# A change to a kernel

A Trainium2 kernel in Tile. Each change is traced through the code before it is run; then its result is given, and at the end why.

## The inputs

From the reference program:

~~~python
D_MODEL = 1024
BATCH = 1
SEQ = 256
DEPTH = 1
N_MIXERS = 3
N_MEM = 256
MIX_WIDTH = (3 * D_MODEL) // 4
XATTN_HEADS = 4
XATTN_WIDTH = D_MODEL - MIX_WIDTH
XATTN_HEAD_DIM = XATTN_WIDTH // XATTN_HEADS
CAT_WIDTH = MIX_WIDTH + XATTN_WIDTH
S5_GROUP = 16
S5_GROUPS = MIX_WIDTH // S5_GROUP
S5_STATE = 64
S5_DT_MIN = 1e-3
S5_DT_MAX = 1e-1
S5_IN = MIX_WIDTH
ML_HEADS = 4
ML_QK = MIX_WIDTH // 2
ML_DQK = ML_QK // ML_HEADS
ML_DV = MIX_WIDTH // ML_HEADS
ML_CONV = 4
ML_CHUNK = 64
ML_IN = 2 * ML_QK + 2 * MIX_WIDTH + 2 * ML_HEADS
RET_HEADS = 4
RET_QK = MIX_WIDTH // 2
RET_DQK = RET_QK // RET_HEADS
RET_DV = MIX_WIDTH // RET_HEADS
RET_CHUNK = 128
RET_IN = 2 * RET_QK + 2 * MIX_WIDTH
ROPE_BASE = 10000.0
N_EXPERTS = 32
TOP_K = 4
D_EXPERT = D_MODEL
SWIGLU_LIMIT = 7.0
SWIGLU_ALPHA = 1.702
MOE_BLOCK = 256
DEEPNORM_ALPHA = (2.0 * DEPTH) ** 0.25
DEEPNORM_BETA = (8.0 * DEPTH) ** -0.25
LN_EPS = 1e-5
kernel_name = 'hybrid_s5_mlstm_retention_moe_deepnorm'
~~~

The reference program's inputs, by name, type and shape:

~~~text
x: float32 [1, 256, 1024]
mem: float32 [1, 256, 1024]
positions: int32 [1, 256]
mem_w_k: float32 [1024, 256]
mem_w_v: float32 [1024, 256]
l0_w_in: float32 [1024, 1024]
l0_s5_a_re: float32 [48, 64]
l0_s5_a_im: float32 [48, 64]
l0_s5_log_dt: float32 [48]
l0_s5_b_re: float32 [48, 64, 16]
l0_s5_b_im: float32 [48, 64, 16]
l0_s5_c_re: float32 [48, 16, 64]
l0_s5_c_im: float32 [48, 16, 64]
l0_s5_d: float32 [768]
l0_s5_w_glu: float32 [768, 768]
l0_s5_b_glu: float32 [768]
l1_w_in: float32 [1024, 2568]
l1_ml_conv_q: float32 [4, 384]
l1_ml_conv_k: float32 [4, 384]
l1_ml_b_i: float32 [4]
l1_ml_b_f: float32 [4]
l1_ml_norm_g: float32 [768]
l2_w_in: float32 [1024, 2560]
l2_ret_norm_g: float32 [768]
l3_w_in: float32 [1024, 1024]
l3_s5_a_re: float32 [48, 64]
l3_s5_a_im: float32 [48, 64]
l3_s5_log_dt: float32 [48]
l3_s5_b_re: float32 [48, 64, 16]
l3_s5_b_im: float32 [48, 64, 16]
l3_s5_c_re: float32 [48, 16, 64]
l3_s5_c_im: float32 [48, 16, 64]
l3_s5_d: float32 [768]
l3_s5_w_glu: float32 [768, 768]
l3_s5_b_glu: float32 [768]
w_out: float32 [1, 1024, 1024]
ln1_g: float32 [1, 1024]
ln1_b: float32 [1, 1024]
ln2_g: float32 [1, 1024]
ln2_b: float32 [1, 1024]
router_w: float32 [1, 1024, 32]
router_b: float32 [1, 32]
exp_w_gu: float32 [1, 32, 1024, 2048]
exp_b_gu: float32 [1, 32, 2048]
exp_w_down: float32 [1, 32, 1024, 1024]
exp_b_down: float32 [1, 32, 1024]
~~~

## The kernel

This version passes the check below. Parts that the changes do not touch are left out, as marked.

~~~python
import math
from contextlib import ExitStack
import concourse.bass as bass
import concourse.tile as tile
from concourse import mybir
from concourse.masks import make_identity
from concourse._compat import with_exitstack
F32 = mybir.dt.float32
I32 = mybir.dt.int32
U32 = mybir.dt.uint32
AF = mybir.ActivationFunctionType
ALU = mybir.AluOpType
AX = mybir.AxisListType
P = 128
D = 1024
NT = 256
KT = D // P
MIX = 768
NG, NS, NH = 48, 64, 16
Q, NC = 8, 32
NE = 32
CAP = 64
ALPHA = 2.0 ** 0.25
LN_EPS = 1e-5
MISS = 8192.0
NBIG = 22
# ... lines 27 to 32 left out
RND = 12582912.0
# ... lines 34 to 64 left out
    dbg=lambda name, ap: None,
):
    nc = tc.nc
    V, S, PE, G, SP = nc.vector, nc.scalar, nc.tensor, nc.gpsimd, nc.sync
    keep = ctx.enter_context(tc.tile_pool(name="keep", bufs=1))
    big = ctx.enter_context(tc.tile_pool(name="big", bufs=NBIG))
    psum = ctx.enter_context(tc.tile_pool(name="psum", bufs=8, space=bass.MemoryType.PSUM))
    dram = ctx.enter_context(tc.tile_pool(name="dram", bufs=1, space=bass.MemoryType.DRAM))
    pre = ExitStack()
    prep = pre.enter_context(tc.tile_pool(name="pre", bufs=1))
    def big_tile(name):
        return big.tile([P, 2048], F32, tag="big", name=name)
    def bank(name):
        return psum.tile([P, 512], F32, tag="ps", name=name)
    def small(name, shape=(P, NG), dt=F32):
        return prep.tile(list(shape), dt, tag=name, name=name)
    def keep_t(name, shape, dt=F32):
        return keep.tile(list(shape), dt, tag=name, name=name)
    last_of = {}
    def pin(ins):
        key = (ins.ins.engine, id(nc.cur_bb.bb))
        if key in last_of:
            tc.add_manual_dep(
                ins.ins, last_of[key],
                mybir.DependencyInfo(mybir.DependencyClass.NoSync, mybir.DependencyReason.DATA), reason="order",
            )
        last_of[key] = ins.ins.name
        return ins
    class Ordered:
        def __init__(self, eng):
            self.eng = eng
        def __getattr__(self, name):
            f = getattr(self.eng, name)
            return f if name == "dma_start" else lambda *a, **k: pin(f(*a, **k))
    S = Ordered(S)
    V = Ordered(V)
    def mm(o, lhsT, rhs, start, stop, shared=False):
        pin(PE.matmul(o, lhsT, rhs, start=start, stop=stop, skip_group_check=shared))
    def tr(o, in_, idn=None):
        pin(PE.transpose(o, in_, ident if idn is None else idn))
    def tt(o, x0, x1, op, eng=None):
        return (eng or V).tensor_tensor(out=o, in0=x0, in1=x1, op=op)
    def ts(o, x0, s1, op0, s2=None, op1=ALU.bypass, eng=None):
        return (eng or V).tensor_scalar(out=o, in0=x0, scalar1=s1, scalar2=s2, op0=op0, op1=op1)
    def stt(o, x0, s, x1, op0, op1):
        return V.scalar_tensor_tensor(out=o, in0=x0, scalar=s, in1=x1, op0=op0, op1=op1)
    ones = keep_t("ones", (P, P))
    V.memset(ones, 1.0)
    ident = keep_t("ident", (P, P))
    make_identity(nc, ident)
    def busy(n):
        ps = bank("busy") if n else None
        for _ in range(n):
            mm(ps[:, 0:P], ones, ones, True, True)
# ... lines 119 to 128 left out
    x_sb = big_tile("x_sb").rearrange("p (i d) -> p i d", i=2)
# ... lines 130 to 164 left out
    for hf, eng in ((0, V.tensor_copy), (1, S.copy)):
# ... lines 166 to 184 left out
    dbg("@xT", None)
    def transposed(name, src):
        t = big_tile(name).rearrange("p (k n) -> p k n", k=KT)
        for i in range(2):
            for k4 in range(2):
                ps = bank(f"{name}{i}{k4}")
                for k in range(4):
                    kt = 4 * k4 + k
                    tr(ps[:, P * k : P * k + P], src[:, i, kt * P : (kt + 1) * P])
                S.copy(t[:, 4 * k4 : 4 * k4 + 4, i * P : (i + 1) * P], ps.rearrange("p (k n) -> p k n", k=4))
        return t
# ... lines 196 to 214 left out
    def together(*chains):
        chains = list(chains)
        while chains:
            chains = [c for c in chains if next(c, chains) is not chains]
    dt, mag, tmp = small("dt"), small("mag"), small("tmp")
    den, num, co_re, co_im = small("den"), small("num"), small("co_re"), small("co_im")
    def denominator():
        yield tt(den, lam_re, lam_re, ALU.mult)
        yield tt(tmp, lam_im, lam_im, ALU.mult)
        yield tt(den, den, tmp, ALU.add)
        yield V.reciprocal(den, den)
    together(dve_exp(dt, par[:, 2, :], "ea"), denominator())
    ang, kf, r1, r2, sgn = small("ang"), small("kf"), small("r1"), small("r2"), small("sgn")
    sn, cs, kh, dl = small("sn"), small("cs"), small("kh"), small("dl")
    def series(o, coef, last):
        yield ts(o, r2, coef[-1], ALU.mult)
        for ck in coef[-2:0:-1]:
            yield stt(o, o, ck, r2, ALU.add, ALU.mult)
        yield stt(o, o, coef[0], last, ALU.add, ALU.mult)
# ... lines 234 to 244 left out
        for _ in range(6):
# ... lines 246 to 252 left out
    def sign():
        for _ in range(3):
            yield
        yield ts(kh, kf, 0.5, ALU.mult, RND, ALU.add)
        yield ts(kh, kh, RND, ALU.subtract, -2.0, ALU.mult)
        yield tt(kh, kh, kf, ALU.add)
        yield tt(kh, kh, kh, ALU.mult)
        yield ts(sgn, kh, -2.0, ALU.mult, 1.0, ALU.add)
    def magnitude():
        yield tt(dl, dt, lam_re, ALU.mult)
        yield from dve_exp(mag, dl, "eb")
    together(angle(), sign(), magnitude())
    def cmul(o_re, o_im, x_re, x_im, y_re, y_im, t1, t2):
        tt(t1, x_re, y_re, ALU.mult)
        tt(t2, x_im, y_im, ALU.mult)
        tt(o_re, t1, t2, ALU.subtract)
        tt(t1, x_re, y_im, ALU.mult)
        tt(t2, x_im, y_re, ALU.mult)
        tt(o_im, t1, t2, ALU.add)
# ... lines 272 to 286 left out
    for n in (1, 2, 4):
        top = [apw[:, k, n : n + 1, :].to_broadcast([P, n, NG]) for k in range(2)]
        cmul(
            apw[:, 0, n + 1 : 2 * n + 1, :], apw[:, 1, n + 1 : 2 * n + 1, :],
            apw[:, 0, 1 : n + 1, :], apw[:, 1, 1 : n + 1, :], top[0], top[1], t1[:, 0:n, :], t2[:, 0:n, :],
        )
    tab = [bank("tab0")[:, 0 : (Q + 1) * NG], bank("tab1")[:, 0 : (Q + 1) * NG]]
    S.copy(tab[0], apw[:, 0].rearrange("p k g -> p (k g)"))
    S.mul(tab[1], apw[:, 1].rearrange("p k g -> p (k g)"), sga)
    tab = [t.rearrange("p (k g) -> p g k", g=NG) for t in tab]
    ca, cb = mats(
        "cab", lambda h: rawc[:, h].rearrange("g q p -> g (q p)"),
        lambda o, v: S.mul(o, v, sgc), lambda o, v, pq: S.mul(o, v, sgc[pq]),
    )
    ca_pad = pad[1]
    G.memset(ca_pad[:, 768:784], 0.0)
    bbt = big_tile("bbt")
    bba, bbb = (bbt[:, 768 * k : 768 * k + 768].rearrange("p (g h) -> p g h", h=NH) for k in range(2))
    tt(bba, ba, co_re.unsqueeze(2).to_broadcast([P, NG, NH]), ALU.mult)
    tt(ba, bb_, co_im.unsqueeze(2).to_broadcast([P, NG, NH]), ALU.mult)
    tt(bba, bba, ba, ALU.add)
    for q in range(2):
        S.copy(bbb[64 * q : 64 * q + 64], bba[64 - 64 * q : P - 64 * q])
    dbg("apw", apw)
    dbg("@M1A", None)
    ptmp = [big_tile(f"ptmp{k}") for k in range(2)]
    def power(name, j, k0, m):
        gs = slice(16 * j, 16 * j + 16)
        o = big_tile(name)
        for dst, mat, tb in ((o, m[0], tab[0]), (ptmp[j % 2], m[1], tab[1])):
            tt(
                dst.rearrange("p (g k h) -> p g k h", g=16, k=Q),
                mat[:, gs, :].unsqueeze(2).to_broadcast([P, 16, Q, NH]),
                tb[:, gs, k0 : k0 + Q].unsqueeze(3).to_broadcast([P, 16, Q, NH]), ALU.mult,
            )
        tt(o, o, ptmp[j % 2], ALU.add, G)
        return [o[:, P * g : P * g + P] for g in range(16)]
    m1p = sum((power(f"m1p{j}", j, 0, (bba, bbb)) for j in range(3)), [])
    dbg("@LD", None)
# ... lines 326 to 331 left out
    for kt in range(KT):
        for q in range(6):
            mm(
                ups[q // 2][:, NT * (q % 2) : NT * (q % 2) + NT], win[kt][:, P * q : P * q + P], xT[:, kt, :],
                kt == 0 and q % 2 == 0, kt == KT - 1, True,
            )
    ut = big_tile("ut")[:, 0:1536].rearrange("p (q s c) -> p q s c", q=6, s=Q)
    for b in range(3):
        S.copy(
            ut[:, 2 * b : 2 * b + 2].rearrange("p q s c -> p q c s"),
            ups[b].rearrange("p (q c s) -> p q c s", q=2, s=Q),
        )
    ud = dram.tile([MIX, NT], F32, tag="ud", name="ud")
# ... lines 345 to 354 left out
    def proj(name, o, lhs_of, rhs_of):
        ps = bank(name)
        for q in range(2):
            for kt in range(KT):
                mm(ps[:, NT * q : NT * q + NT], lhs_of(q, kt), rhs_of(q, kt), kt == 0, kt == KT - 1)
        S.copy(o, ps.rearrange("p (q n) -> p q n", q=2))
    proj("qps", xqT, lambda q, kt: win[kt][:, MIX + P * q : MIX + P * q + P], lambda q, kt: xT[:, kt, :])
    dbg("@M1B", None)
    m1t = []
    for j in range(3):
        t = big_tile(f"m1t{j}")
        for g4 in range(4):
            ps = bank(f"m1tp{j}{g4}")
            for n in range(4):
                tr(ps[:, P * n : P * n + P], m1p[16 * j + 4 * g4 + n])
            S.copy(t[:, 512 * g4 : 512 * g4 + 512], ps)
        m1t += [t[:, P * g : P * g + P] for g in range(16)]
    dbg("@W", None)
# ... lines 373 to 376 left out
    for a in range(2):
        pa = slice(64 * a, 64 * a + 64)
        for o, src in ((cv[pa, 0], cs), (cv[pa, 1], sn), (mv_[pa], mag)):
            G.tensor_copy(o, src[pa].rearrange("p (r a) -> p a r", a=2)[:, a])
    e_, f_ = small("e_", (P, 2, 24)), small("f_", (P, 2, 24))
    r8 = small("r8", (P, 24, NC))
# ... lines 383 to 388 left out
    def cmul4(o_re, o_im, x_re, x_im, y_re, y_im, t):
        yield tt(t[0], x_re, y_re, ALU.mult)
        yield tt(t[1], x_im, y_im, ALU.mult)
        yield tt(t[2], x_re, y_im, ALU.mult)
        yield tt(t[3], x_im, y_re, ALU.mult)
        yield tt(o_re, t[0], t[1], ALU.subtract)
        yield tt(o_im, t[2], t[3], ALU.add)
    def sq(o, i_):
        return cmul4(o[:, 0], o[:, 1], i_[:, 0], i_[:, 1], i_[:, 0], i_[:, 1], s4)
    for o, i_ in ((e_, cv), (f_, e_), (e_, f_)):
        together(sq(o, i_))
# ... lines 400 to 402 left out
    while n < NC:
        b_ = [cur[:, q].unsqueeze(2).to_broadcast([P, 24, n]) for q in range(2)]
        together(
            cmul4(
                wre[:, :, n : 2 * n], wim[:, :, n : 2 * n], wre[:, :, 0:n], wim[:, :, 0:n], b_[0], b_[1],
                [u[:, :, 0:n] for u in us],
            ),
            sq(nxt, cur) if 2 * n < NC else iter(()),
        )
        n, cur, nxt = 2 * n, nxt, cur
    for _ in range(3):
        tt(mv_, mv_, mv_, ALU.mult)
    G.tensor_copy(r8, mv_.unsqueeze(2).to_broadcast([P, 24, NC]))
    G.memset(r8[:, :, 0], 0.0)
    dbg("@K", None)
# ... lines 418 to 421 left out
    for b in range(3):
        ps = bank(f"kb{b}")
        for l in range(4):
            for j in range(4):
                g = 12 * j + 4 * b + l
                mm(
                    ps[32 * j : 32 * j + 32, P * l : P * l + P], ca_pad[:, NH * g : NH * g + 2 * NH], m1p[g],
                    l == 0, True, True,
                )
        S.copy(kr[:, b, :], ps)
    for b in range(3):
        ps = bank(f"kc{b}")
        for l in range(4):
            tr(ps[:, P * l : P * l + P], kr[:, b, P * l : P * l + P])
        S.copy(
            k_sb.rearrange("p (j l) h -> p l j h", j=4)[:, 4 * b : 4 * b + 4],
            ps.rearrange("p (l j h) -> p l j h", l=4, j=4)[:, :, :, 0:NH],
# ... lines 439 to 441 left out
    kd = dram.tile([48, row], F32, tag="kd", name="kd")
    SP.dma_start(kd[:, 0 : 7 * 256].rearrange("r (k n) -> r k n", k=7), zt.unsqueeze(1).to_broadcast([48, 7, 256]))
    tj = []
    for j in range(3):
# ... lines 446 to 453 left out
        SP.dma_start(t, bass.AP(tensor=kj.tensor, offset=kj.offset, ap=[[256, Q], [row, NH], [1, 2048]]))
# ... lines 455 to 458 left out
    dbg("@KM", None)
    proj("kps", kT, lambda q, kt: wk[:, kt, P * q : P * q + P], lambda q, kt: memT[:, kt, :])
    wr = keep_t("wr", (P, KT, NE))
    SP.dma_start(wr, router_w[0].rearrange("(k p) n -> p k n", p=P))
    bgu = keep_t("bgu", (2 * NE, D))
    for b in range(2):
        SP.dma_start(bgu[NE * b : NE * b + NE, :], b_gu[0, :, D * b : D * b + D])
    dbg("@SM", None)
    scores = []
    for i in range(2):
        sc = [bank(f"sc{i}{e}") for e in range(2)]
        for h2 in range(2):
            for e in range(2):
                pe = slice(64 * e, 64 * e + 64)
                mm(
                    sc[e][:, NT * h2 : NT * h2 + NT], xqT[pe, h2, i * P : (i + 1) * P], kT[pe, h2, :],
                    True, True, True,
                )
        scores.append(sc)
    dbg("@SIN", None)
    s_in = big_tile("s_in")[:, 0:1536].rearrange("p (l n) -> p l n", l=6)
    for r2 in range(3):
        ps = bank(f"sip{r2}")
        for rr in range(2):
            for a in range(2):
                for j in range(4):
                    gl = 2 * (2 * r2 + rr) + a
                    mm(
                        ps[32 * j : 32 * j + 32, 256 * rr : 256 * rr + 256]
                        .rearrange("p (q a s) -> p a q s", q=2, a=2)[:, a],
                        u_sb[:, 12 * j + gl, :], m1t[12 * j + gl].rearrange("p (q s) -> p q s", q=2),
                        rr == 0 and a == 0, True, True,
                    )
        S.copy(s_in[:, 2 * r2 : 2 * r2 + 2, :], ps.rearrange("p (l n) -> p l n", l=2))
    svt = big_tile("sv")
    sv = [svt[:, 768 * q : 768 * q + 768] for q in range(2)]
    for q in range(2):
        dst = sv[q].rearrange("p (j l c) -> p l j c", j=4, l=6)
        for l0, l1 in ((0, 4), (4, 6)):
            ps = bank(f"stp{q}{l0}")
            for n in range(l1 - l0):
                tr(ps[:, P * n : P * n + P], s_in[:, l0 + n, P * q : P * q + P])
            S.copy(dst[:, l0:l1], ps[:, 0 : P * (l1 - l0)].rearrange("p (l j c) -> p l j c", j=4, c=NC))
    dbg("@M2A", None)
    m2 = sum((power(f"m2{j}", j, 1, (ca, cb)) for j in range(3)), [])
    dbg("@SMb", None)
    prob = big_tile("prob").rearrange("p (i h m) -> p i h m", i=2, h=4)
    for i, sc in enumerate(scores):
        mx, sm = small(f"mx{i}", (P, 4)), small(f"sm{i}", (P, 4))
        for e in range(2):
# ... lines 509 to 513 left out
        for hd in range(4):
            S.activation(
                prob[:, i, hd, :], sc[hd % 2][:, NT * (hd // 2) : NT * (hd // 2) + NT], AF.Exp,
                bias=mx[:, hd : hd + 1], scale=0.125, accum_out=sm[:, hd : hd + 1],
            )
        V.reciprocal(sm, sm)
# ... lines 520 to 527 left out
    r8f = r8.rearrange("p r c -> p (r c)")
    for o, x0, x1, op in ((g_re, s_re, s_im, ALU.add), (g_im, s_im, s_re, ALU.subtract)):
        tt(ta, x0, w_re, ALU.mult)
        tt(tb, x1, w_im, ALU.mult)
        tt(ta, ta, tb, op)
        V.tensor_tensor_scan(out=o, data0=r8f, data1=ta, initial=0.0, op0=ALU.mult, op1=ALU.add)
# ... lines 534 to 536 left out
    def load_wo(k2):
        t = big_tile(f"wo{k2}").rearrange("p (k n) -> p k n", k=2)
        if k2 == 3:
            SP.dma_start(t, w_out[0, MIX:D, :].rearrange("(k p) n -> p k n", p=P))
        elif k2 < 2:
            SP.dma_start(t, ov[0:P, 2 * k2 : 2 * k2 + 2, :])
        else:
            op = ov[P:192].rearrange("r (q e) n -> e r q n", e=2)
            for e in range(2):
                SP.dma_start(t[64 * e : 64 * e + 64], op[e])
        return [t[:, 0, :], t[:, 1, :]]
    wo += load_wo(3)
    dbg("@SC2", None)
# ... lines 550 to 552 left out
    def most(t):
        return t.rearrange("p (r c) -> p r c", c=NC)[:, :, 0 : NC - 1]
    for q, y0, y1, op in ((0, w_re, w_im, ALU.subtract), (1, w_im, w_re, ALU.add)):
        tt(most(ta), most(g_re), most(y0), ALU.mult)
        tt(most(tb), most(g_im), most(y1), ALU.mult)
        for a in range(2):
            pa = slice(64 * a, 64 * a + 64)
            tt(xv[64 * q : 64 * q + 64, a, :, 1:NC], most(ta)[pa], most(tb)[pa], op)
    dbg("@VM", None)
    proj("vmp", vm, lambda q, kt: memT[:, kt, P * q : P * q + P], lambda q, kt: wv[:, kt, :])
    dbg("@LGL", None)
    wgl = []
    gv = w_glu.rearrange("(j r) n -> r j n", r=192)
    for k2 in range(3):
        t = big_tile(f"wgl{k2}")[:, 0:1536].rearrange("p (k n) -> p k n", k=2)
        if k2 < 2:
            SP.dma_start(t, gv[0:P, 2 * k2 : 2 * k2 + 2, :])
        else:
            gp = gv[P:192].rearrange("r (q e) n -> e r q n", e=2)
            for e in range(2):
# ... lines 573 to 577 left out
    for i in range(2):
        for m in range(2):
            ps = bank(f"pTp{i}{m}")
            for hd in range(4):
                tr(ps[:, P * hd : P * hd + P], prob[:, i, hd, m * P : (m + 1) * P])
            S.copy(pT[:, m, :, i * P : (i + 1) * P], ps.rearrange("p (h n) -> p h n", h=4))
    pv = bank("pv")
    for h2 in range(2):
        for m in range(2):
            for e in range(2):
                hd = 2 * h2 + e
                mm(
                    pv[64 * e : 64 * e + 64, NT * h2 : NT * h2 + NT], vm[:, m, 64 * hd : 64 * hd + 64],
                    pT[:, m, hd, :], m == 0 and h2 == 0, m == 1, True,
                )
    S.copy(ymem, pv.rearrange("p (q n) -> p q n", q=2))
    for k2 in range(3):
        wo += load_wo(k2)
# ... lines 596 to 598 left out
    def out_mem(i):
        for hf in range(2):
            for q in range(2):
                mm(yp[i][hf], cat[q][:, i * P : (i + 1) * P], wo[q][:, 512 * hf : 512 * hf + 512], q == 0, False)
    out_mem(1)
    dbg("@Yt", None)
    yb = [bank(f"yb{b}") for b in range(3)]
    def y_out(gl, j):
        return yb[gl // 4][32 * j : 32 * j + 32, P * (gl % 4) : P * (gl % 4) + P]
    for gl in range(12):
        for j in range(4):
            mm(
                y_out(gl, j).rearrange("p (t h) -> p t h", h=NH), u_sb[:, 12 * j + gl, :], tj[12 * j + gl],
                gl % 4 == 0, False, True,
            )
    dbg("@Yx", None)
    for gl in range(12):
        for j in range(4):
            mm(
                y_out(gl, j), xs[:, 12 * j + gl, :], m2[12 * j + gl],
                False, True, True,
            )
    dbg("@GEL", None)
# ... lines 622 to 633 left out
    for t4 in range(2):
        ts_ = slice(4 * t4, 4 * t4 + 4)
        ps = bank(f"yTa{t4}")
        for t in range(4):
            tr(ps[:, P * t : P * t + P], yg[:, 4 * t4 + t, 0:8, :].rearrange("p g h -> p (g h)"))
        (S.copy if t4 else V.tensor_copy)(yT_v[:, ts_, 0:4, :], ps.rearrange("p (t q c) -> p t q c", t=4, q=4))
    for t4 in range(2):
        ts_ = slice(4 * t4, 4 * t4 + 4)
        ps = bank(f"yTb{t4}")
        for t in range(4):
            tr(ps[0:64, P * t : P * t + P], yg[:, 4 * t4 + t, 8:12, :].rearrange("p g h -> p (g h)"))
        for e, eng in ((0, V.tensor_copy), (1, S.copy)):
            eng(
                yT_v[64 * e : 64 * e + 64, ts_, 4:6, :],
                ps[0:64, :].rearrange("p (t q e c) -> p e t q c", t=4, q=2, e=2)[:, e],
            )
    bgp = bank("bgp")
    tr(bgp[:, 0:6], bg6, ident[0:6, 0:6])
    bglu = small("bglu", (P, 6))
    V.tensor_copy(bglu, bgp[:, 0:6])
    tr(bgp[:, 8:24], gl16, ident[0:16, 0:16])
    gcol, wg, rb2 = small("gcol", (P, 16)), keep_t("wg", (P, KT, NE)), keep_t("rb2", (1, NE))
    V.tensor_copy(gcol, bgp[:, 8:24])
    tt(wg, wr, gcol[:, 0:KT].unsqueeze(2).to_broadcast([P, KT, NE]), ALU.mult, G)
    rbp = bank("rbp")
    for kt in range(KT):
        mm(rbp[0:1, 0:NE], gcol[:, KT + kt : KT + kt + 1], wr[:, kt, :], kt == 0, False)
    mm(rbp[0:1, 0:NE], ones[0:1, 0:1], rb, False, True)
    V.tensor_copy(rb2, rbp[0:1, 0:NE])
    ymT = big_tile("ymT")[:, 0:1536].rearrange("p (q n) -> p q n", q=6)
    for mq in range(6):
        ps = bank(f"zp{mq}")
        for kq in range(6):
            if mq < 4:
                mm(ps[:, 0:NT], wgl[kq][:, 192 * mq : 192 * mq + P], yT[:, kq, :], kq == 0, kq == 5)
                continue
            for e in range(2):
                c0 = 192 * (2 * (mq - 4) + e) + P
                mm(ps[64 * e : 64 * e + 64, 0:NT], wgl[kq][:, c0 : c0 + 64], yT[:, kq, :], kq == 0, kq == 5, True)
        S.activation(sgm[:, mq % 2, :], ps[:, 0:NT], AF.Sigmoid, bias=bglu[:, mq : mq + 1], scale=1.0)
        tt(ymT[:, mq, :], yT[:, mq, :], sgm[:, mq % 2, :], ALU.mult)
    dbg("ymT", ymT)
    dbg("@OUT", None)
    x_sb = big_tile("x2").rearrange("p (i d) -> p i d", i=2)
    for i in (1, 0):
        SP.dma_start(x_sb[:, i, :], x[0, i * P : (i + 1) * P, :])
    gb = big_tile("gb").rearrange("p (r n) -> p r n", r=2)
    def spread(o, src):
        for r in range(2):
            for hf in range(2):
                ps = bank(f"{o.name}{r}{hf}")
                mm(ps, ident[0:2, r : r + 1].to_broadcast([2, P]), src[:, 512 * hf : 512 * hf + 512], True, True)
                S.copy(o[:, r, 512 * hf : 512 * hf + 512], ps)
    for r, src in enumerate((ln1_g, ln1_b)):
        SP.dma_start(gb[:, r, :], src.rearrange("o n -> (o n)").partition_broadcast(P))
    def norm_stats(pre_, hf, n):
        st = keep_t(f"st{n}", (P, 2, 6)) if hf == 0 else norm_of[n]
        norm_of[n] = st
        V.bn_stats(st[:, hf, :], pre_[:, 512 * hf : 512 * hf + 512])
    norm_of = {}
    def norm_of_stats(n):
        mv = keep_t(f"mv{n}", (P, 2))
        ve, yv, tv_ = (keep_t(f"{k}{n}", (P, 1)) for k in ("ve", "yv", "tv"))
        sh = keep_t(f"sh{n}", (P, 1), I32)
        V.bn_aggr(mv, norm_of[n])
        ts(ve, mv[:, 1:2], LN_EPS, ALU.add)
        ts(sh, ve.bitcast(I32), 1, ALU.arith_shift_right)
        ts(yv.bitcast(I32), sh, -1.0, ALU.mult, float(0x5F3759DF), ALU.add)
        f = 1.0
        for _ in range(3):
            stt(tv_, yv, ve, yv, ALU.mult, ALU.mult)
            stt(yv, tv_, 3.0 * f * f, yv, ALU.subtract, ALU.mult)
            f = -2.0 * f**3
        ts(yv, yv, 1.0 / f, ALU.mult)
        return mv[:, 0:1], yv
    iota_i, iota_j = small("iota_i", (P, CAP), I32), small("iota_j", (P, NE), I32)
    iota64 = keep_t("iota64", (P, CAP))
    G.iota(iota_i, pattern=[[1, CAP]], base=-int(MISS), channel_multiplier=0)
    G.tensor_copy(iota64, iota_i)
    iota32 = keep_t("iota32", (P, NE))
    G.iota(iota_j, pattern=[[1, NE]], base=0, channel_multiplier=0)
    G.tensor_copy(iota32, iota_j)
    lower = keep_t("lower", (P, P))
    G.affine_select(
        out=lower, in_=ones, compare_op=ALU.is_gt, fill=0.0, base=0, pattern=[[1, P]], channel_multiplier=-1
    )
    h_sb = big_tile("h_sb").rearrange("p (i d) -> p i d", i=2)
    def affine(i, hf, eng):
        hs = slice(512 * hf, 512 * hf + 512)
        tt(h_sb[:, i, hs], x_sb[:, i, hs], gb[:, 0, hs], ALU.mult, eng)
        tt(h_sb[:, i, hs], h_sb[:, i, hs], gb[:, 1, hs], ALU.add, eng)
    cat += [ymT[:, q, :] for q in range(6)]
    for i in range(2):
        for hf in range(2):
            hs = slice(512 * hf, 512 * hf + 512)
            for q in range(2, 8):
                mm(yp[i][hf], cat[q][:, i * P : (i + 1) * P], wo[q][:, hs], False, q == 7)
            stt(x_sb[:, i, hs], x_sb[:, i, hs], ALPHA, yp[i][hf], ALU.mult, ALU.add)
            norm_stats(x_sb[:, i, :], hf, f"a{i}")
        mean, rs = norm_of_stats(f"a{i}")
        for hf in range(2):
            hs = slice(512 * hf, 512 * hf + 512)
            ts(x_sb[:, i, hs], x_sb[:, i, hs], mean, ALU.subtract, rs, ALU.mult)
        affine(i, 0, G)
        if i == 0:
            affine(i, 1, G)
    bdt = big_tile("bd")
    bd = bdt[0:NE, 0:D]
    SP.dma_start(bd, b_down[0])
    dbg("@router", None)
    hT = big_tile("hT").rearrange("p (k n) -> p k n", k=KT)
    lg, m8, ix = keep_t("lg", (P, 2, NE)), keep_t("m8", (P, 2, 8)), keep_t("ix", (P, 2, 8), U32)
    ixf, ex, sm2 = keep_t("ixf", (P, 2, 4)), keep_t("ex", (P, 2, 4)), keep_t("sm2", (P, 2))
    oh4, og4 = (bdt[:, D + NT * k : D + NT * k + NT].rearrange("p (i k e) -> p i k e", i=2, e=NE) for k in (1, 2))
    msk, gate, rk = (keep_t(n, (P, 2, NE)) for n in ("msk", "gate", "rk"))
    def logits(i):
        for k4 in range(2):
            ps = bank(f"hTp{i}{k4}")
            for k in range(4):
                kt = 4 * k4 + k
                tr(ps[:, P * k : P * k + P], x_sb[:, i, kt * P : (kt + 1) * P])
            S.copy(hT[:, 4 * k4 : 4 * k4 + 4, i * P : (i + 1) * P], ps.rearrange("p (k n) -> p k n", k=4))
        ps = bank(f"lgp{i}")
        mm(ps[0:NE, 0:P], rb2, ones[0:1, :], True, False)
        for kt in range(KT):
            mm(ps[0:NE, 0:P], wg[:, kt, :], hT[:, kt, i * P : (i + 1) * P], False, kt == KT - 1)
        lgt = bdt[0:NE, D + 768 + P * i : D + 768 + P * i + P]
        S.copy(lgt, ps[0:NE, 0:P])
        return lgt
    def logits_t(i, lgt):
        ps = bank(f"lgq{i}")
        tr(ps[:, 0:NE], lgt, ident[0:NE, 0:NE])
        return ps[:, 0:NE]
    def chosen(i, lgp):
        V.tensor_copy(lg[:, i, :], lgp)
        V.max(out=m8[:, i, :], in_=lg[:, i, :])
        V.max_index(out=ix[:, i, :], in_max=m8[:, i, :], in_values=lg[:, i, :])
        V.tensor_copy(ixf[:, i, :], ix[:, i, 0:4])
        tt(
            oh4[:, i], iota32.unsqueeze(1).to_broadcast([P, 4, NE]), ixf[:, i].unsqueeze(2).to_broadcast([P, 4, NE]),
            ALU.is_equal,
        )
        V.tensor_reduce(out=msk[:, i, :], in_=oh4[:, i].rearrange("p k e -> p e k"), axis=AX.X, op=ALU.add)
    def ranks(i, ps):
        stt(rk[:, i, :], msk[:, i, :], -MISS, ps, ALU.mult, ALU.add)
    def up_bias(n, sel):
        ps = [bank(f"gu{b}_{n}") for b in range(2)]
        for hf in range(2):
            for b in range(2):
                mm(
                    ps[b][64 * hf : 64 * hf + 64, :], sel[b],
                    bgu[NE * b : NE * b + NE, 512 * hf : 512 * hf + 512], True, False, True,
                )
        return ps
    def sel_of(e):
        return [ident[NE * b : NE * b + NE, NE * b + e : NE * b + e + 1].to_broadcast([NE, CAP]) for b in range(2)]
    lg0 = logits(0)
    ps = up_bias("e0", sel_of(0))
# ... lines 792 to 795 left out
    rkp0, rkp1 = bank("rkp0"), bank("rkp1")
    mm(rkp0[:, 0:NE], lower, msk[:, 0, :], True, True)
    ranks(0, rkp0[:, 0:NE])
    busy(2)
    lg1 = logits_t(1, lg1)
    mm(rkp1[:, 0:NE], ones, msk[:, 0, :], True, False, True)
    dbg("@experts", None)
    acc = big_tile("acc").rearrange("p (i d) -> p i d", i=2)
    def acc_init():
        ps = bank("gTp")
        for i in range(2):
            tr(ps[0:NE, P * i : P * i + P], gate[:, i, :])
        gT = bdt[0:NE, D : D + 2 * P].rearrange("p (i t) -> p i t", i=2)
        S.copy(gT, ps[0:NE, 0:NT].rearrange("p (i n) -> p i n", i=2))
        for i in range(2):
            for hf in range(2):
                ps = bank(f"aip{i}{hf}")
                mm(ps, gT[:, i, :], bd[:, 512 * hf : 512 * hf + 512], True, True)
                V.scalar_tensor_tensor(
                    out=acc[:, i, 512 * hf : 512 * hf + 512], in0=h_sb[:, i, 512 * hf : 512 * hf + 512],
                    scalar=ALPHA, in1=ps, op0=ALU.mult, op1=ALU.add,
                )
    pre.close()
    work = ctx.enter_context(tc.tile_pool(name="work", bufs=2))
    def wt(shape, tag, name, dt=F32):
        n = 2 if tag in ("ogT", "y") else 1
        return work.tile(list(shape), dt, tag=tag, name=f"{tag}_{name}", bufs=n)
    def gather(n, rank, base, between=lambda: None):
        oh = wt((P, 2, CAP), "oh", n)
        ps = bank(f"xgp_{n}")
        for i in range(2):
            if i:
                between()
            ts(oh[:, i, :], base, rank[i], ALU.is_equal)
            for kt in range(KT):
                mm(
                    ps[:, CAP * kt : CAP * kt + CAP], h_sb[:, i, kt * P : (kt + 1) * P], oh[:, i, :],
                    kt == 0 and i == 0, i == 1, True,
                )
        xg = wt((P, KT, CAP), "xg", n)
        S.copy(xg, ps.rearrange("p (k c) -> p k c", k=KT))
        return xg
    def slot_gates(og, rank, gt, base):
        for i in range(2):
            ts(og[:, i, :], base, rank[i], ALU.is_equal, gt[i], ALU.mult)
    def gates_t(n, og, k):
        ps = bank(f"ogp_{n}")
        for i in range(2):
            tr(ps[0:k, P * i : P * i + P], og[:, i, 0:k])
        ogT = wt((P, 2, P), "ogT", n)
        S.copy(ogT[0:k], ps[0:k, 0:NT].rearrange("p (i t) -> p i t", i=2))
        return ogT
    def up(ps, xg, w_of):
        for kt in range(KT):
            w = w_of(kt)
            for b in range(2):
                for hf in range(2):
                    mm(
                        ps[b][64 * hf : 64 * hf + 64, :], xg[:, kt, :],
                        w[:, D * b + 512 * hf : D * b + 512 * hf + 512], False, kt == KT - 1, True,
                    )
    def act(n, ps):
        xl_, xr = wt((P, 512), "xl", n), wt((P, 512), "xr", n)
        sg = wt((P, 512), "sg", n)
        V.tensor_scalar(out=xl_, in0=ps[0], scalar1=7.0, scalar2=None, op0=ALU.min)
        S.activation(sg, xl_, AF.Sigmoid, scale=1.702)
        V.tensor_scalar(out=xr, in0=ps[1], scalar1=7.0, scalar2=-7.0, op0=ALU.min, op1=ALU.max)
        V.scalar_tensor_tensor(out=xr, in0=xr, scalar=1.0, in1=xl_, op0=ALU.add, op1=ALU.mult)
        V.tensor_tensor(out=xr, in0=xr, in1=sg, op=ALU.mult)
        return xr
    def act_t(n, a):
        ps = bank(f"atp_{n}")
        for c in range(4):
            tr(ps[:, P * c : P * c + P], a[:, P * c : P * c + P])
        at = wt((P, 512), "xl", f"t{n}")
        S.copy(at, ps)
        at = at.rearrange("p (c s) -> p c s", c=4)
        return at
    def down(n, at, w_of, y):
        ps = bank(f"dn_{n}")
        for kk in range(KT):
            w = w_of(kk)
            for dh in range(2):
                mm(
                    ps[64 * dh : 64 * dh + 64, :], at[:, kk % 4, 64 * (kk // 4) : 64 * (kk // 4) + 64],
                    w[:, 512 * dh : 512 * dh + 512], kk == 0, kk == KT - 1, True,
                )
        for dh, eng in ((0, V.tensor_copy), (1, S.copy)):
            eng(y[:, 512 * dh : 512 * dh + 512], ps[64 * dh : 64 * dh + 64, :])
    def combine(n, y, ogT, done=lambda i, dh: None):
        for i in range(2):
            for dh in range(2):
                ps = bank(f"cb{i}{dh}_{n}")
                ds_ = slice(512 * dh, 512 * dh + 512)
                mm(ps, ogT[:, i, :], y[:, ds_], True, True)
                last_of["acc"] = tt(acc[:, i, ds_], acc[:, i, ds_], ps, ALU.add).ins.name
                done(i, dh)
    def load_gu(n, src, kt):
        t = big_tile(f"gu{kt}_{n}")
        SP.dma_start(t, src[kt * P : (kt + 1) * P, :])
        return t
    def load_down(n, src, k2):
        t = big_tile(f"dn{k2}_{n}").rearrange("p (k n) -> p k n", k=2)
        SP.dma_start(t, src[2 * k2 * P : (2 * k2 + 2) * P, :].rearrange("(k p) n -> p k n", p=P))
        return [t[:, 0, :], t[:, 1, :]]
    def gather_of(e, *between):
        return gather(f"e{e}", [rk[:, i, e : e + 1] for i in range(2)], iota64, *between)
    def slot_gates_of(e):
        slot_gates(
            og[:, :, CAP * (e % 2) : CAP * (e % 2) + CAP], [rk[:, i, e : e + 1] for i in range(2)],
            [gate[:, i, e : e + 1] for i in range(2)], iota64,
        )
    def rest_of_ranks():
        chosen(1, lg1)
        busy(0)
        mm(rkp1[:, 0:NE], lower, msk[:, 1, :], False, True, True)
        ranks(1, rkp1[:, 0:NE])
        busy(3)
    xg = gather_of(0, rest_of_ranks)
    V = nc.vector
    for i in range(2):
        tt(ex[:, i, :], m8[:, i, 0:4], m8[:, i, 0:1].to_broadcast([P, 4]), ALU.subtract)
        S.activation(ex[:, i, :], ex[:, i, :], AF.Exp, accum_out=sm2[:, i : i + 1])
    V.reciprocal(sm2, sm2)
    tt(ex, ex, sm2.unsqueeze(2).to_broadcast([P, 2, 4]), ALU.mult)
    tt(og4, oh4, ex.unsqueeze(3).to_broadcast([P, 2, 4, NE]), ALU.mult)
    for i in range(2):
        V.tensor_reduce(out=gate[:, i, :], in_=og4[:, i].rearrange("p k e -> p e k"), axis=AX.X, op=ALU.add)
    og = wt((P, 2, 2 * CAP), "og", "e0")
    slot_gates_of(0)
    cnt_f = keep_t("cnt_f", (1, 1))
    dbg("rk", rk)
    dbg("gate", gate)
    y = last = None
    for e in range(NE):
        gu = [load_gu(f"e{e}", w_gu[0, e], kt) for kt in range(KT)]
        dn = []
        for k2 in range(4):
            dn += load_down(f"e{e}", w_down[0, e], k2)
        if e == NE - 1:
            cnt = wt((1, 1), "cnt", "cnt", I32)
            tc.add_manual_dep(
                V.tensor_copy(cnt, cnt_f).ins, last_of["acc"],
                mybir.DependencyInfo(mybir.DependencyClass.NoSync, mybir.DependencyReason.DATA), reason="order",
            )
            fullest = nc.values_load(cnt, min_val=0, max_val=NT)
        up(ps, xg, lambda kt: gu[kt])
        if e == 0:
            for i in range(2):
                mm(rkp0[0:1, NE : 2 * NE], ones[:, 0:1], msk[:, i, :], i == 0, i == 1, True)
            V.tensor_reduce(out=cnt_f, in_=rkp0[0:1, NE : 2 * NE], axis=AX.X, op=ALU.max)
            acc_init()
        a = act(f"e{e}", ps)
        if e % 2 == 0:
            y = wt((P, D), "y", f"e{e}")
        if last is not None:
            combine(*last)
            last = None
        if e + 1 < NE:
            if e % 2:
                ogT = gates_t(f"e{e}", og, P)
                og = wt((P, 2, 2 * CAP), "og", f"e{e + 1}")
            xg = gather_of(e + 1)
            slot_gates_of(e + 1)
        elif e % 2:
            ogT = gates_t(f"e{e}", og, P)
        at = act_t(f"e{e}", a)
        if e + 1 < NE:
            ps = up_bias(f"e{e + 1}", sel_of(e + 1))
        down(f"e{e}", at, lambda kk: dn[kk], y[64 * (e % 2) : 64 * (e % 2) + 64, :])
        if e % 2:
            last = (f"e{e}", y, ogT)
    combine(*last)
    with tc.If(fullest > CAP):
        ecur, pidx = keep_t("ecur", (P, 1)), keep_t("pidx", (P, 1))
        pidx_i, tidx = keep_t("pidx_i", (P, 1), I32), keep_t("tidx", (P, 1), I32)
        G.iota(pidx_i, pattern=[[0, 1]], base=0, channel_multiplier=1)
        V.tensor_scalar(out=tidx, in0=pidx_i, scalar1=31, scalar2=None, op0=ALU.bitwise_and)
        V.tensor_copy(pidx, tidx)
        V.memset(ecur, 0.0)
        with tc.For_i(0, NE, 1) as e:
            eoh, esel = wt((P, NE), "eoh", "f"), wt((P, 1), "esel", "f")
            V.tensor_scalar(out=eoh, in0=iota32, scalar1=ecur, scalar2=None, op0=ALU.is_equal)
            V.tensor_tensor(out=esel, in0=pidx, in1=ecur, op=ALU.is_equal)
            er, eg, et = wt((P, 2), "er", "f"), wt((P, 2), "eg", "f"), wt((P, 2, NE), "et", "f")
            eb = eoh.unsqueeze(1).to_broadcast([P, 2, NE])
            V.tensor_tensor(out=et, in0=rk, in1=eb, op=ALU.mult)
            V.tensor_reduce(out=er, in_=et, axis=AX.X, op=ALU.add)
            V.tensor_tensor(out=et, in0=gate, in1=eb, op=ALU.mult)
            V.tensor_reduce(out=eg, in_=et, axis=AX.X, op=ALU.add)
            sel = [esel[NE * b : NE * b + NE, :].to_broadcast([NE, CAP]) for b in range(2)]
            for rnd in range(1, NT // CAP):
                base = wt((P, CAP), "base", f"b{rnd}")
                ts(base, iota64, float(CAP * rnd), ALU.add)
                og = wt((P, 2, 2 * CAP), "og", f"f{rnd}")
                erank = [er[:, i : i + 1] for i in range(2)]
                xg = gather(f"f{rnd}", erank, base)
                slot_gates(og[:, :, 0:CAP], erank, [eg[:, i : i + 1] for i in range(2)], base)
                ogT = gates_t(f"f{rnd}", og, CAP)
                gsrc = w_gu[0, bass.ds(e, 1)].rearrange("o k n -> (o k) n")
                dsrc = w_down[0, bass.ds(e, 1)].rearrange("o k n -> (o k) n")
                ps = up_bias(f"f{rnd}", sel)
                up(ps, xg, lambda kt: load_gu(f"f{rnd}", gsrc, kt))
                a = act(f"f{rnd}", ps)
                dn = []
                for k2 in range(4):
                    dn += load_down(f"f{rnd}", dsrc, k2)
                y = wt((P, D), "y", f"f{rnd}")
                down(f"f{rnd}", act_t(f"f{rnd}", a), lambda kk: dn[kk], y[0:CAP, :])
                combine(f"f{rnd}", y[0:CAP, :], ogT[0:CAP])
            V.tensor_scalar(out=ecur, in0=ecur, scalar1=1.0, scalar2=None, op0=ALU.add)
    dbg("@ln2", None)
    rows2 = big_tile("rows2")[0:2, 0:D]
    for r, src in enumerate((ln2_g, ln2_b)):
        SP.dma_start(rows2[r : r + 1, :], src)
    gb2 = big_tile("gb2").rearrange("p (r n) -> p r n", r=2)
    spread(gb2, rows2)
    for i in range(2):
        o = big_tile(f"o{i}")[:, 0:D]
        for hf in range(2):
            norm_stats(acc[:, i, :], hf, f"b{i}")
        mean, rs = norm_of_stats(f"b{i}")
        for hf in range(2):
            hs = slice(512 * hf, 512 * hf + 512)
            stt(acc[:, i, hs], acc[:, i, hs], mean, gb2[:, 0, hs], ALU.subtract, ALU.mult)
            stt(o[:, hs], acc[:, i, hs], rs, gb2[:, 1, hs], ALU.mult, ALU.add)
            (SP if hf else S).dma_start(out[0, i * P : (i + 1) * P, hs], o[:, hs])
_INS = [
    'x', 'mem', 'mem_w_k', 'mem_w_v', 'l0_w_in', 'l0_s5_a_re', 'l0_s5_a_im', 'l0_s5_log_dt', 'l0_s5_b_re',
    'l0_s5_b_im', 'l0_s5_c_re', 'l0_s5_c_im', 'l0_s5_d', 'l0_s5_w_glu', 'l0_s5_b_glu', 'w_out', 'ln1_g', 'ln1_b',
    'ln2_g', 'ln2_b', 'router_w', 'router_b', 'exp_w_gu', 'exp_b_gu', 'exp_w_down', 'exp_b_down',
]
_OUTS = [((1, 256, 1024), 'float32')]
def kernel(**inputs):
    import numpy as _np
    import concourse.bacc as _bacc
    import concourse.tile as _tile
    from concourse import mybir as _mybir
    from concourse.bass_utils import run_bass_kernel_spmd as _run
    nc = _bacc.Bacc("TRN2", target_bir_lowering=False, num_devices=1)
    arrays, args = {}, []
    for name in _INS:
        a = _np.ascontiguousarray(inputs[name])
        arrays[f"in_{name}_dram"] = a
        args.append(nc.dram_tensor(f"in_{name}_dram", a.shape, _mybir.dt.from_np(a.dtype), kind="ExternalInput").ap())
    for i, (shape, dtype) in enumerate(_OUTS):
        dt = _mybir.dt.from_np(_np.dtype(dtype))
        args.append(nc.dram_tensor(f"out_{i}_dram", shape, dt, kind="ExternalOutput").ap())
    with _tile.TileContext(nc) as tc:
        kernel_body(tc, *args)
    r = _run(nc, [arrays], core_ids=[0])
    got = tuple(r.results[0][f"out_{i}_dram"] for i in range(len(_OUTS)))
    return got[0]
~~~

## The check

Each version is built for the chip and then run in the instruction-level simulator with its race detector on. The run must end, and the outputs must be finite and agree with the reference within bounds. A version can fail by a data race, a semaphore race, a deadlock, NaN or inf, wrong values, a read of memory that it has not written, or a refusal by the build. The simulator fills memory that was never written with NaN and refuses most reads of bytes that still belong to an earlier tile. Tile gives a tile its slot at its first write; tiles of one tag take their slots in the order in which the code first writes them, while other ready work may be reordered; a deadlock over slots is found when the kernel is built.

## Change 1, to the kernel above

~~~diff
--- before.py
+++ after.py
@@ -678,18 +678,12 @@
     for i in (1, 0):
         SP.dma_start(x_sb[:, i, :], x[0, i * P : (i + 1) * P, :])
     gb = big_tile("gb").rearrange("p (r n) -> p r n", r=2)
-    def spread(o, src):
-        for r in range(2):
-            for hf in range(2):
-                ps = bank(f"{o.name}{r}{hf}")
-                mm(ps, ident[0:2, r : r + 1].to_broadcast([2, P]), src[:, 512 * hf : 512 * hf + 512], True, True)
-                S.copy(o[:, r, 512 * hf : 512 * hf + 512], ps)
     for r, src in enumerate((ln1_g, ln1_b)):
         SP.dma_start(gb[:, r, :], src.rearrange("o n -> (o n)").partition_broadcast(P))
-    def norm_stats(pre_, hf, n):
+    def norm_stats(half, hf, n):
         st = keep_t(f"st{n}", (P, 2, 6)) if hf == 0 else norm_of[n]
         norm_of[n] = st
-        V.bn_stats(st[:, hf, :], pre_[:, 512 * hf : 512 * hf + 512])
+        V.bn_stats(st[:, hf, :], half)
     norm_of = {}
     def norm_of_stats(n):
         mv = keep_t(f"mv{n}", (P, 2))
@@ -729,8 +723,8 @@
             for q in range(2, 8):
                 mm(yp[i][hf], cat[q][:, i * P : (i + 1) * P], wo[q][:, hs], False, q == 7)
             stt(x_sb[:, i, hs], x_sb[:, i, hs], ALPHA, yp[i][hf], ALU.mult, ALU.add)
-            norm_stats(x_sb[:, i, :], hf, f"a{i}")
-        mean, rs = norm_of_stats(f"a{i}")
+            norm_stats(x_sb[:, i, hs], hf, f"{i}")
+        mean, rs = norm_of_stats(f"{i}")
         for hf in range(2):
             hs = slice(512 * hf, 512 * hf + 512)
             ts(x_sb[:, i, hs], x_sb[:, i, hs], mean, ALU.subtract, rs, ALU.mult)
@@ -907,7 +901,6 @@
         )
     def rest_of_ranks():
         chosen(1, lg1)
-        busy(0)
         mm(rkp1[:, 0:NE], lower, msk[:, 1, :], False, True, True)
         ranks(1, rkp1[:, 0:NE])
         busy(3)
@@ -926,8 +919,44 @@
     cnt_f = keep_t("cnt_f", (1, 1))
     dbg("rk", rk)
     dbg("gate", gate)
+    def gb2_of(n):
+        rows2 = big_tile(f"rows2_{n}")[0:2, 0:D]
+        for r, src in enumerate((ln2_g, ln2_b)):
+            SP.dma_start(rows2[r : r + 1, :], src)
+        return big_tile(f"gb2_{n}").rearrange("p (r n) -> p r n", r=2), rows2
+    def spread_gb2(n, gb2, rows2):
+        for r in range(2):
+            for hf in range(2):
+                hs = slice(512 * hf, 512 * hf + 512)
+                bc = bank(f"bc{r}{hf}_{n}")
+                mm(bc, ident[0:2, r : r + 1].to_broadcast([2, P]), rows2[:, hs], True, True)
+                S.copy(gb2[:, r, hs], bc)
+    def finish(n, src, gb2, early):
+        o = big_tile(f"o_{n}").rearrange("p (i d) -> p i d", i=2)
+        for i in range(2):
+            for hf in range(2):
+                early(i, hf)
+                norm_stats(src[i][hf], hf, f"{i}")
+            mean, rs = norm_of_stats(f"{i}")
+            nb = keep_t(f"nb{i}", (P, 1))
+            stt(nb, mean, -1.0, rs, ALU.mult, ALU.mult)
+            for hf in (1, 0):
+                hs = slice(512 * hf, 512 * hf + 512)
+                oh = o[:, i, hs]
+                if hf:
+                    S.activation(oh, src[i][hf], AF.Identity, bias=nb, scale=rs)
+                    tt(oh, oh, gb2[:, 0, hs], ALU.mult, G)
+                    tt(oh, oh, gb2[:, 1, hs], ALU.add, V if i else G)
+                else:
+                    stt(oh, src[i][hf], mean, gb2[:, 0, hs], ALU.subtract, ALU.mult)
+                    stt(oh, oh, rs, gb2[:, 1, hs], ALU.mult, ALU.add)
+            for hf in range(2):
+                hs = slice(512 * hf, 512 * hf + 512)
+                (SP if hf else S).dma_start(out[0, i * P : (i + 1) * P, hs], o[:, i, hs])
     y = last = None
     for e in range(NE):
+        if e == NE - 2:
+            gb2, rows2 = gb2_of("e")
         gu = [load_gu(f"e{e}", w_gu[0, e], kt) for kt in range(KT)]
         dn = []
         for k2 in range(4):
@@ -945,6 +974,13 @@
                 mm(rkp0[0:1, NE : 2 * NE], ones[:, 0:1], msk[:, i, :], i == 0, i == 1, True)
             V.tensor_reduce(out=cnt_f, in_=rkp0[0:1, NE : 2 * NE], axis=AX.X, op=ALU.max)
             acc_init()
+        if e == NE - 2:
+            spread_gb2("e", gb2, rows2)
+        if e == NE - 1:
+            accp = [[bank(f"accp{i}{hf}") for hf in range(2)] for i in range(2)]
+            for i in range(2):
+                for hf in range(2):
+                    mm(accp[i][hf], ident, acc[:, i, 512 * hf : 512 * hf + 512], True, False)
         a = act(f"e{e}", ps)
         if e % 2 == 0:
             y = wt((P, D), "y", f"e{e}")
@@ -965,7 +1001,14 @@
         down(f"e{e}", at, lambda kk: dn[kk], y[64 * (e % 2) : 64 * (e % 2) + 64, :])
         if e % 2:
             last = (f"e{e}", y, ogT)
-    combine(*last)
+    _, y, ogT = last
+    finish(
+        "e", accp, gb2,
+        lambda i, hf: mm(accp[i][hf], ogT[:, i, :], y[:, 512 * hf : 512 * hf + 512], False, True),
+    )
+    for i in range(2):
+        for hf in range(2):
+            S.copy(acc[:, i, 512 * hf : 512 * hf + 512], accp[i][hf])
     with tc.If(fullest > CAP):
         ecur, pidx = keep_t("ecur", (P, 1)), keep_t("pidx", (P, 1))
         pidx_i, tidx = keep_t("pidx_i", (P, 1), I32), keep_t("tidx", (P, 1), I32)
@@ -1004,22 +1047,13 @@
                 down(f"f{rnd}", act_t(f"f{rnd}", a), lambda kk: dn[kk], y[0:CAP, :])
                 combine(f"f{rnd}", y[0:CAP, :], ogT[0:CAP])
             V.tensor_scalar(out=ecur, in0=ecur, scalar1=1.0, scalar2=None, op0=ALU.add)
-    dbg("@ln2", None)
-    rows2 = big_tile("rows2")[0:2, 0:D]
-    for r, src in enumerate((ln2_g, ln2_b)):
-        SP.dma_start(rows2[r : r + 1, :], src)
-    gb2 = big_tile("gb2").rearrange("p (r n) -> p r n", r=2)
-    spread(gb2, rows2)
-    for i in range(2):
-        o = big_tile(f"o{i}")[:, 0:D]
-        for hf in range(2):
-            norm_stats(acc[:, i, :], hf, f"b{i}")
-        mean, rs = norm_of_stats(f"b{i}")
-        for hf in range(2):
-            hs = slice(512 * hf, 512 * hf + 512)
-            stt(acc[:, i, hs], acc[:, i, hs], mean, gb2[:, 0, hs], ALU.subtract, ALU.mult)
-            stt(o[:, hs], acc[:, i, hs], rs, gb2[:, 1, hs], ALU.mult, ALU.add)
-            (SP if hf else S).dma_start(out[0, i * P : (i + 1) * P, hs], o[:, hs])
+    with tc.If(fullest > CAP):
+        gb2, rows2 = gb2_of("f")
+        spread_gb2("f", gb2, rows2)
+        finish(
+            "f", [[acc[:, i, 512 * hf : 512 * hf + 512] for hf in range(2)] for i in range(2)], gb2,
+            lambda i, hf: None,
+        )
 _INS = [
     'x', 'mem', 'mem_w_k', 'mem_w_v', 'l0_w_in', 'l0_s5_a_re', 'l0_s5_a_im', 'l0_s5_log_dt', 'l0_s5_b_re',
     'l0_s5_b_im', 'l0_s5_c_re', 'l0_s5_c_im', 'l0_s5_d', 'l0_s5_w_glu', 'l0_s5_b_glu', 'w_out', 'ln1_g', 'ln1_b',
~~~

### Trace

1. Hunks in order.
- H1: `spread` is removed. `norm_stats` takes a ready half, shape [128, 512].
- H2: the LN1 tags become `st0/st1`, `mv0/mv1` and so on, in pool `keep` (bufs=1).
- H3: `busy(0)` is removed.
- H4: adds `gb2_of` (big tiles `rows2`, `gb2`), `spread_gb2` (four `bc` banks) and `finish` (big tile `o`, keep tile `nb{i}`, tags `st{i}` again, DMAs to `out`). `gb2_of("e")` is called at e=30.
- H5: `spread_gb2` runs at e=30. At e=31 four banks `accp[i][hf]`, tag "ps", are seeded from `acc` by identity matmuls, before `act`.
- H6: the last `combine` becomes accumulation into `accp` inside `finish`, then `accp` is copied back to `acc`.
- H7: the old LN2 tail becomes a second `tc.If` that runs `finish("f")` from `acc`.

2. H1 to H3. `x_sb[:, i, hs]` names the same bytes as `x_sb[:, i, :][:, 512*hf:512*hf+512]`. `busy(0)` took no bank (`if n else None`) and looped zero times, so no instruction and no wait goes with it.

3. Shared keep tags. Does `finish` meet LN1's `st0`, `mv0`, `yv0` still live? Their last readers are LN1's `V.bn_aggr` and `ts(x_sb..., mean, ..., rs)`, long before the expert loop. Each new tile is written first: `bn_stats` at hf=0 writes `st[:, 0, :]`, hf=1 writes `st[:, 1, :]` through `norm_of[n]`, and `bn_aggr` reads both. `nb` is written by `stt` before `S.activation` reads it. The single slot is free in time.

4. What does `acc` hold when the seed reads it? `last` is set only when `e % 2` is 1, and `combine(*last)` runs in the next trip after `act`.
- e=0: `acc_init()` writes `acc`. `last` is None.
- e=1: sets `last` for the pair (0,1). e=2 combines it.
- e=29: sets `last` for (28,29). e=30 combines it and sets `last = None`.
- e=31: `last` is None, so there is no combine. The seed `mm(accp[i][hf], ident, acc[:, i, ...], True, False)` follows e=30's four `tt(acc, acc, ps, add)` in code, and Tile tracks the read after write.
The seed holds everything but pair (30,31), and `finish` adds that pair through `ogT` from `gates_t("e31", og, P)` and `y`, whose rows 0:64 come from e=30 and rows 64:128 from e=31.

5. PSUM slots at e=31, with 8 in the pool. Order of first writes: `gu0_e31`, `gu1_e31` (`up_bias` in trip 30), `dn_e30`, `accp00`, `accp01`, `accp10`, `accp11`, `ogp_e31`, `atp_e31`, `dn_e31`.
- At the seed: gu0, gu1, possibly `dn_e30`, plus four makes 7. Earlier banks of trip 30 (`bc`, `cb`, `xgp_e31`, `atp_e30`) are released by copies and adds that need nothing from trip 31.
- `ogp_e31` is the eighth at worst. `act` frees gu0 and gu1 with its two `tensor_scalar` reads, which need only `up`, earlier in the pinned PE order.
- `atp_e31` and `dn_e31` then take freed slots, with 4 held plus at most 3.
- `rkp0` was last read at e=0, and `rkp1` and `lg1` before the loop.
Can a slot wait point forward in the PE chain? No waiting bank needs an `accp` release. The `accp` tiles end at the four `S.copy(acc..., accp...)`, which come before the first `tc.If`.

6. The open accumulation group. Between the seed (start True) and `mm(accp[i][hf], ogT[:, i, :], y[...], False, True)`, PE writes `ogp`, `atp` and `dn`. The Trainium skill, "PSUM — Partial Sum Buffer", states that a first matmul clears the written-bits only in the 2 KiB bank holding its output. Each `bank()` is [128, 512] fp32, a whole bank, and the four `accp` tiles stay live, so no other tile occupies those banks. The seed writes all 128 partitions by 512 columns, so every bit is set and the second matmul adds. Shapes: lhsT [128,128], rhs [128,512], output one bank. Each group has one start and one stop in a bank of its own.

7. Big slots, 22 in the pool. Long-lived tiles at e=30: `h_sb`, `acc`, and possibly none of `bdt`, `hT`, `x2`, `gb`, whose last reads lie at or before e=0. New: `rows2_e`, `gb2_e`. `gb2_e` is created before the loads of e=30 but takes its slot at its first write, `S.copy(gb2[:, 0, 0:512], bc)`, which in code follows the twelve loads of e=30 and precedes those of e=31. Worst case at that write: `h_sb`, `acc`, `rows2`, 8 `gu`, 4 `dn` of e=30 and 4 `dn` of e=29 give 19, so `gb2` is the twentieth. `o_e` is first written after `down("e31")`: `acc`, `gb2`, `h_sb` and at most 12 weights leave room. Inside the loop of the first `If`, 8 `gu`, 4 `dn` and `acc`, `h_sb` stay under 22.

8. Engines and operands in `finish("e")`.
- `bn_stats`, and `stt(oh, src[i][0], mean, gb2...)` on VectorE, each take one PSUM tensor input. The same skill page allows at most one.
- `S.activation(oh, src[i][1], Identity, bias=nb, scale=rs)` reads PSUM on ScalarE with two [128,1] fp32 pointers. The Trainium skill, "ScalarE: Activation LUTs", allows both as per-partition pointers and lists identity in every table set.
- The GpSimd `tt` calls touch `oh` and `gb2`, both in SBUF, on the same partitions.
- `V = nc.vector` is rebound in the enclosing scope, so in `V if i else G` the name `V` is plain `nc.vector`: VectorE for i=1, GpSimd for i=0.
Bank conflicts: ScalarE reads `accp[i][1]` only after `rs` exists, which needs both `bn_stats`. The copy-back on ScalarE reads `accp[i][0]`, which VectorE also reads. Both touch one tile, and Tile serialises two engines on one bank of a tensor.

9. Arithmetic. hf=1: `nb = (mean * -1) * rs`, so `src*rs + nb = (src - mean)*rs`, then times gamma, plus beta. hf=0: `(src - mean)*gamma`, then `*rs + beta`. Row 0 of `gb2` is `ln2_g` and row 1 is `ln2_b`, by `ident[0:2, r:r+1]`. Both DMAs follow the writes of their half, and together they cover rows 0:256 and columns 0:1024.

10. The overflow path. If `fullest > 64`, the first `If` adds the extra rounds to `acc`, which the copy-back has completed and which `finish("e")` never normalised in place. The second `If` builds its own `gb2`, rewrites the keep tags and stores `out` again. Are the two stores to `out` ordered? An `If` block is scheduled as a unit apart from outside instructions, and Tile tracks write after write. `fullest` is a loaded value used twice and is not rewritten. `last_of["acc"]` at e=31 still names e=30's last add.

11. Weighing. No certain fault turned up. The riskiest new access is the accumulation into `accp`, held open across `gates_t`, `act_t` and `down` of e=31. It is closed by the seed line with start True on a private bank, issued after e=30's `combine`, and by a bank count that peaks at 8. The remaining risk is the builder's handling of tags and `fullest` reused in a second `If`, on which the Trainium skill does not say. The version is expected to pass.

Verdict before the run: it passes the check (chance of passing: 73 in 100).

### Result

The version passed the check.

## Why change 1 passed

A near version deadlocked:

~~~text
DeadlockException: Deadlock detected!
Tile gu0_f1_5733 (needed by I-5663, BassTileConditionalBlock from kernel.py::1008) is waiting for a slot of tag 'big' of pool 'big' (bufs=22); only 4 of that tag's slots are held (by acc_1386, gb2_5333, h_sb_1225, o_5598), but this control-flow block can't start until as many are free as its body uses.
If the tiles on a line above must be live at the same time, raise bufs= for their tag or give some of them another tag.
  line 1071, in kernel: with _tile.TileContext(nc) as tc:
~~~

From that version to this one (the hunks that bear on the fault; one other is left out):

~~~diff
--- before.py
+++ after.py
@@ -920,5 +920,18 @@
     dbg("rk", rk)
     dbg("gate", gate)
-    def finish(n, src, early):
+    def gb2_of(n):
+        rows2 = big_tile(f"rows2_{n}")[0:2, 0:D]
+        for r, src in enumerate((ln2_g, ln2_b)):
+            SP.dma_start(rows2[r : r + 1, :], src)
+        return big_tile(f"gb2_{n}").rearrange("p (r n) -> p r n", r=2), rows2
+    def spread_gb2(n, gb2, rows2):
+        for r in range(2):
+            for hf in range(2):
+                hs = slice(512 * hf, 512 * hf + 512)
+                bc = bank(f"bc{r}{hf}_{n}")
+                mm(bc, ident[0:2, r : r + 1].to_broadcast([2, P]), rows2[:, hs], True, True)
+                S.copy(gb2[:, r, hs], bc)
+    def finish(n, src, gb2, early):
+        o = big_tile(f"o_{n}").rearrange("p (i d) -> p i d", i=2)
         for i in range(2):
             for hf in range(2):
@@ -944,8 +957,5 @@
     for e in range(NE):
         if e == NE - 2:
-            rows2 = big_tile("rows2")[0:2, 0:D]
-            for r, src in enumerate((ln2_g, ln2_b)):
-                SP.dma_start(rows2[r : r + 1, :], src)
-            gb2 = big_tile("gb2").rearrange("p (r n) -> p r n", r=2)
+            gb2, rows2 = gb2_of("e")
         gu = [load_gu(f"e{e}", w_gu[0, e], kt) for kt in range(KT)]
         dn = []
@@ -998,7 +1003,6 @@
             last = (f"e{e}", y, ogT)
     _, y, ogT = last
-    o = big_tile("o").rearrange("p (i d) -> p i d", i=2)
     finish(
-        "e", accp,
+        "e", accp, gb2,
         lambda i, hf: mm(accp[i][hf], ogT[:, i, :], y[:, 512 * hf : 512 * hf + 512], False, True),
     )
@@ -1045,6 +1049,9 @@
             V.tensor_scalar(out=ecur, in0=ecur, scalar1=1.0, scalar2=None, op0=ALU.add)
     with tc.If(fullest > CAP):
+        gb2, rows2 = gb2_of("f")
+        spread_gb2("f", gb2, rows2)
         finish(
-            "f", [[acc[:, i, 512 * hf : 512 * hf + 512] for hf in range(2)] for i in range(2)], lambda i, hf: None
+            "f", [[acc[:, i, 512 * hf : 512 * hf + 512] for hf in range(2)] for i in range(2)], gb2,
+            lambda i, hf: None,
         )
 _INS = [
~~~

The tightest place was the `big` pool at the first `with tc.If(fullest > CAP)`. The deciding rule comes from the message: a control-flow block starts only when as many slots of the tag are free as its body uses.

In the near version, `gb2 = big_tile("gb2")` and `o = big_tile("o")` were made once, and `finish("f")` in the second `If` used them again, so both stayed live across the first `If`. The message names four holders, `acc_1386`, `gb2_5333`, `h_sb_1225` and `o_5598`. That left 22 − 4 = 18 free slots, too few, and `gu0_f1_5733` waited.

Here `o = big_tile(f"o_{n}")` sits inside `finish`, and the second `If` opens with `gb2, rows2 = gb2_of("f")`. The "e" tiles are last read in `finish("e")`, before the block. Only `acc` and `h_sb` cross it, leaving 20 free. The kernel before the change had the same 20, because its `gb2` and `o{i}` were created after the block.

The body creates 3 × (8 + 4) = 36 `big` tiles. Its exact demand is not printed; the two results put it likely at 19 or 20. A version with only one of the two tiles freed was not run, nor was any run on a chip.

The trace in hindsight. The forecast was right. It reached the outcome while missing the tightest place. Step 7 is false on the first `If`: "8 `gu`, 4 `dn` and `acc`, `h_sb` stay under 22" counts 12 slots for the body. The message shows a demand above 18. That count would also have cleared the near version, at 16. Step 10 quoted the saving fact, "builds its own `gb2`", without tying it to slots. Step 11 ranked `accp` riskiest. Steps 4 to 6 recount correctly. Step 7's release of `x2` and `gb` rested partly on left-out lines. The result settles that the build accepts the reused tags and `fullest` in a second `If`; it does not show whether either block ran.

To carry over. When a change adds or moves tiles around a `tc.If` or `tc.For_i` block, list every tile of the tag that is written before the block and used inside or after it, and do not take one round's peak as the block's demand: here one round holds 12, yet 18 free slots were too few. Nor need as many slots be free as the body creates tiles: this version passed with 20 free against 36 created.
